# A change to a kernel

A Trainium2 kernel in raw Bass. Each change is traced through the code before it is run; then its result is given, and at the end why.

## The inputs

From the reference program:

~~~python
D_MODEL = 1024
BATCH = 1
SEQ = 256
DEPTH = 2
HEAD_DIM = 64
HG_HEADS = 4
HG_WIDTH = HG_HEADS * HEAD_DIM
HG_CHUNK = 64
ATT_HEADS = 8
ATT_KV_HEADS = 2
ATT_WIDTH = ATT_HEADS * HEAD_DIM
ATT_KV_WIDTH = ATT_KV_HEADS * HEAD_DIM
WINDOW = 128
ROPE_THETA = 10000.0
SG_GROUPS = 4
SG_WIDTH = SG_GROUPS * HEAD_DIM
SG_CHUNK = 128
MIX_WIDTH = HG_WIDTH + ATT_WIDTH + SG_WIDTH
IN_SPLITS = (HG_WIDTH, HG_WIDTH, HG_WIDTH, HG_WIDTH,
             ATT_WIDTH, ATT_KV_WIDTH, ATT_KV_WIDTH,
             SG_WIDTH, SG_WIDTH)
IN_WIDTH = sum(IN_SPLITS)
D_FF = 2816
PLE_DIM = 256
N_NORMS = 8
EPS = 1e-6
MASK_VALUE = -1e30
LB_FLOOR = 1e-30
N_META = 16
N_A_LAYERS = DEPTH // 2
N_B_LAYERS = DEPTH - N_A_LAYERS
CONV_W = 3
N_HEADS = 8
QK_NOPE_DIM = 128
QK_ROPE_DIM = 64
V_DIM = 128
Q_RANK = 384
KV_RANK = 256
Q_BLOCK = 128
N_GROUPS = 8
EXPERTS_PER_GROUP = 8
N_EXPERTS = N_GROUPS * EXPERTS_PER_GROUP
TOP_K_IN_GROUP = 2
D_EXPERT = 256
EXPERT_BLOCK = 128
NORM_EPS = 1e-6
def setup_inputs(seed=0):
    out = dict(first_inputs(seed))
    for name, value in second_inputs(seed + 1).items():
        if name != "x":
            out[name + "_2"] = value
    return out
def setup_inputs(seed=0):
    import zlib
    import numpy as np
    out = dict(_drawn_inputs(seed))
    spreads = {}
    factors = {'attn_sinks': 4.041,
     'norm_mix_g_2': 3.59,
     'norm_ffn_g_2': 3.805,
     'kv_norm_g_2': 8.0,
     'ckv_norm_g_2': 8.0,
     'cq_norm_g_2': 8.0,
     'final_norm_g_2': 2.827}
    for name, (base, spread) in spreads.items():
        noise = np.random.default_rng([zlib.crc32(name.encode()), seed]).standard_normal(out[name].shape)
        drawn = base * np.exp(spread * noise) if base else spread * noise
        out[name] = __import__('jax').numpy.asarray(drawn.astype(out[name].dtype))
    for name, factor in factors.items():
        out[name] = (out[name] * factor).astype(out[name].dtype)
    return out
~~~

## The kernel

This version passes the check below. Parts that the changes do not touch are left out, as marked.

~~~python
from contextlib import ExitStack
import numpy as np
import concourse.bass as bass
from concourse import mybir
F32 = mybir.dt.float32
I32 = mybir.dt.int32
ALU = mybir.AluOpType
ACT = mybir.ActivationFunctionType
AX = mybir.AxisListType
P = 128
D = 1024
KD = D // P
SEQ = 256
DEPTH = 2
META = 16
T2 = META + SEQ
EPS = 1e-6
SLOTS = 4
# ... lines 19 to 26 left out
NE = 64
BLK = 32
TOPK = 2
GROUP = SLOTS
MAX_BLOCKS = NE + (T2 * TOPK) // BLK
MAX_GROUPS = -(-MAX_BLOCKS // GROUP)
# ... lines 33 to 43 left out
def const_table():
# ... lines 45 to 53 left out
    put("ident", (p == c))
# ... lines 55 to 110 left out
ARENA = 12288
# ... lines 112 to 204 left out
class MoeSemaphores:
    def __init__(self, sem):
# ... lines 207 to 213 left out
        self.xgT_ready = sem("xgT_ready")
        self.hid_turned = sem("hid_turned")
        self.hidT_ready = sem("hidT_ready")
        self.silu = sem("silu")
        self.hidden = sem("hidden")
        self.y_copied = sem("y_copied")
        self.weights_ready = sem("weights_ready")
        self.dn_loaded = sem("dn_loaded")
        self.dn_used = sem("dn_used")
        self.combined = sem("combined")
        self.added = sem("added")
def build(nc, A, out):
    ctx = ExitStack()
    with ctx:
        def sb(name, shape, dt=F32):
            return ctx.enter_context(nc.sbuf_tensor(name, shape, dt))
        S = Semaphores(lambda name: ctx.enter_context(nc.semaphore(name)))
# ... lines 231 to 242 left out
        arena = sb("arena", [P, ARENA])
        PS = ctx.enter_context(nc.psum_tensor("PS", [P, 8, 512], F32))
# ... lines 245 to 250 left out
        ident = cst("ident")
# ... lines 252 to 261 left out
        posi = small[:, 106:108].bitcast(I32)
# ... lines 263 to 270 left out
        tables = arena[:, 12032:12288]
# ... lines 272 to 279 left out
        def take(at, shape):
            n = int(np.prod(shape))
            assert at + n <= ARENA, (at, shape)
            v = arena[:, at:at + n]
# ... lines 284 to 309 left out
        rprod = arena[:, 11264:12288]
# ... lines 311 to 372 left out
        def tile2(v):
            return v.rearrange("p (a b) -> p a b", a=2)
# ... lines 375 to 389 left out
        HALF = KD // 2
        M = [MoeSemaphores(lambda name: ctx.enter_context(nc.semaphore(f"moe{i}_{name}"))) for i in range(DEPTH)]
        cb = take(0, [2, 2, T2])
        zp = take(1088, [2, T2 + 2])
        cy = take(1636, [2, T2])
        convT = take(2180, [KD, T2])
        rb3, rb3sq = arena[:, 4400:4400 + T2], arena[:, 4672:4672 + T2]
        diag3 = take(4944, [3, P])
        strips = take(5328, [2, 512])
        conv_out_a = take(6352, [10, 512])
        conv_out_b = rowsf[:, 1024:4096].rearrange("p (k n) -> p k n", k=6)
        def conv_out(n, k):
            if n == 0:
                return conv_out_a[:, k, :]
            return conv_out_a[:, 8 + k, :] if k < 2 else conv_out_b[:, k - 2, :]
        wr = take(11704, [KD, NG + NE])
        gk = arena[:, 12280:12288]
        lg2 = take(576, [3, NG + NE])
        r8 = [take(800 + 24 * i, [3, 8]) for i in range(10)]
        r1 = [arena[:, 1044 + 4 * i:1047 + 4 * i] for i in range(12)]
        e1, e2, msel, rsel, ta, tb = [take(1100 + 192 * i, [3, NE]) for i in range(6)]
        e12 = take(1100, [2, 3, NE])
        tab = take(1868, [2, 3, NE])
        rank6, slot6, over6, extra6 = [arena[:, 3280 + 6 * i:3286 + 6 * i].rearrange("p (a t) -> p a t", a=2) for i in range(4)]
        sums = take(1100 + 192 * 2, [5, NE])
        thr = take(2252, [NE, 8])
        nextra, xend, xstart, first_slot, extra_slot = [arena[:, 2764 + 64 * i:2828 + 64 * i] for i in range(5)]
        dg = arena[:, 8800:8864]
        endcol = arena[:, 3148:3149]
# ... lines 419 to 424 stand in the diff
        oh1, onehot = take(3312, [3, P]), take(3696, [3, P])
        xgT = take(4400, [KD, P])
        sl = arena[:, 5424:5680]
        hid2 = arena[:, 5680:5936]
        hidT = take(5936, [2, P])
        ysb = arena[:, 6704:7728]
        weightsT = arena[:, 7728:7728 + T2]
        weights_, weights1 = take(8000, [3, P]), take(8400, [3, P])
        wgt = {i: arena[:, 10800 + 4 * i:10803 + 4 * i] for i in range(2)}
        lat = take(0, [3, KV_RANK + ROPE2 + Q_RANK])
        ckvT = take(2112, [2, T2])
        cqT = take(2656, [3, T2])
        krT = arena[:, 3472:3472 + T2]
        qrT = take(3744, [NH2 // 2, T2])
        val = take(4832, [3, NH2 * P])
        qr = take(7904, [3, NH2 * ROPE2])
        qro = take(9440, [3, NH2 * ROPE2])
        kro = take(10976, [3, 2, ROPE2])
        knT, qnT = xT2, xT
        prob = [take(0, [4, T2]), take(1088, [4, T2])]
        probT = [take(7904, [4, 3, P]), take(9440, [4, 3, P])]
        STEPS = [(t, hf) for t in range(3) for hf in range(2)]
        def keys(t):
            return {0: (META + P, [0, 2]), 1: (T2, [0, 1, 2]), 2: (META, [2])}[t]
        def mla_weights(sp, groups):
            def load(n, slot, parts):
                for dst, src in parts:
# ... lines 452 to 458 stand in the diff
                    load(0, 0, [(dkv, A["w_dkv_2"].rearrange("(k p) f -> p k f", p=P)),
                                (dq[:, 0:4], A["w_dq_2"][0].rearrange("(k p) f -> p k f", p=P)[:, 0:4]),
                                (dq[:, 4:8], A["w_dq_2"][0].rearrange("(k p) f -> p k f", p=P)[:, 4:8])])
                elif j == 1:
                    src, dst = A["w_ukv_2"].rearrange("(k p) f -> p k f", p=P), slot_w(1, 2, 2 * D)
                    load(1, 1, [(dst[:, k:k + 1], src[:, k:k + 1]) for k in range(2)])
                elif j == 2:
                    src, dst = A["w_uq_2"][0].rearrange("(k p) f -> p k f", p=P), slot_w(2, 3, 1536)
                    load(2, 2, [(dst[:, k:k + 1], src[:, k:k + 1]) for k in range(3)])
            wo = A["w_o_2"][0].rearrange("(k p) f -> p k f", p=P)
            load(3, 3, [(slot_w(3, KD, 512)[:, a:a + 4], wo[:, a:a + 4, 0:512]) for a in (0, 4)])
            sp.wait_ge(S.mla_down_done, 1)
            load(4, 0, [(slot_w(0, KD, 512)[:, a:a + 4], wo[:, a:a + 4, 512:1024]) for a in (0, 4)])
        MLA_LOADS = [3, 2, 3, 2, 2]
        def mla_down_views():
            return (ring[:, 0, 0:KD * 320].rearrange("p (k f) -> p k f", k=KD),
                    ring[:, 0, KD * 320:KD * 704].rearrange("p (k f) -> p k f", k=KD))
        def mla_pe(pe, turn):
            mm = nc.tensor.matmul
            for t in range(2):
                for n in range(2):
                    h2_turn(2, t, n, 4 + 2 * t + n, 2 * t + n + 1)
            h2_turn(2, 2, 0, 3, 5)
            dkv, dq = mla_down_views()
            pe.wait_ge(S_mla[0], 16 * MLA_LOADS[0])
            for t in range(3):
                pe.wait_ge(S.h2T_vec, H2T_VEC[2] + (2 * t + 2 if t < 2 else 5))
                dense_rows(xT2, dkv, t, t, 320, KD)
                pe.wait_ge(S.h2T_act, H2T_ACT[2] + min(2 * t + 2, 4))
# ... lines 488 to 490 left out
            for t in range(3):
                w = META if t == 2 else P
                for bank, c0 in ((3, 0), (4, P), (5, 320), (6, 320 + P), (7, 320 + 2 * P)):
                    nc.tensor.transpose(PS[:, bank, xcol(t)], lat[0:w, t, c0:c0 + P], ident[0:w, 0:w])
                last = nc.tensor.transpose(PS[:, 0, xcol(t)], kro[0:w, t].rearrange("p a b -> p (a b)"), ident[0:w, 0:w])
# ... lines 496 to 529 left out
            for pair in range(NH2 // 2):
                b = bank_of(n)
                for t in range(3):
                    w = META if t == 2 else P
                    last = nc.tensor.transpose(PS[:, b, xcol(t)], qro[0:w, t, pair * P:(pair + 1) * P], ident[0:w, 0:w])
# ... lines 535 to 552 left out
            def outputs(s):
# ... lines 554 to 556 left out
                for i in range(4):
                    for c in pieces:
                        ck = META if c == 2 else P
                        last = nc.tensor.transpose(PS[0:ck, b + i, c * P:c * P + w], prob[s % 2][0:w, i, xcol(c)], ident[0:w, 0:w])
# ... lines 561 to 578 left out
        def mla_act(act):
# ... lines 580 to 597 left out
            def copy(dst, w, cols_):
                nonlocal n
                act.wait_ge(S.mla_products, n + 1)
                a_.activation(dst, PS[0:w, n % 8, 0:cols_], ACT.Copy).then_inc(S.mla_copied, 1)
# ... lines 602 to 614 left out
            for s, (t, hf) in enumerate(STEPS):
# ... lines 616 to 623 left out
                if nx:
                    a_.activation(probT[s % 2][:, :, 0:nx, :], PS[:, b:b + 4, 0:nx * P].rearrange("p i (c q) -> p i c q", q=P), ACT.Copy)
                a_.activation(probT[s % 2][0:META, :, 2, 0:w], PS[0:META, b:b + 4, 2 * P:2 * P + w], ACT.Copy).then_inc(S.mla_probsT, 1)
# ... lines 627 to 710 left out
        def second_weights(sp, load):
# ... lines 712 to 716 left out
            sp.wait_ge(S.h_upd, 9)
            for a, b in ((0, 3), (3, 6), (6, 8)):
                sp.dma_start(conv_out_a[:, a:b], w[:, a:b, 0:512]).then_inc(S.final_loaded, 16)
            sp.dma_start(conv_out_a[:, 8:10], w[:, 0:2, 512:1024]).then_inc(S.final_loaded, 16)
            for a, b in ((2, 5), (5, 8)):
                sp.dma_start(conv_out_b[:, a - 2:b - 2], w[:, a:b, 512:1024]).then_inc(S.final_loaded, 16)
            groups = experts(sp, 0)
            mla_weights(sp, groups)
            experts(sp, 1)
        def experts(sp, i):
            def part(e, j, n):
                src = A["expert_parts"][i][e]
                return sp.dma_start(ring[:, j, PART * n:PART * (n + 1)], src[:, n].rearrange("o p w -> p (o w)"))
            def gate_up(e, j, half):
                part(e, j, half).then_inc(gu_loaded[i][half], 16)
            def down(e, j):
                part(e, j, 2).then_inc(M[i].dn_loaded, 16)
            for half in range(2):
                for j in range(GROUP):
                    if half == 0:
                        sp.wait_ge(slot_free[i][j], 1)
                    gate_up(slice(j, j + 1), j, half)
            for j in range(GROUP):
                down(slice(j, j + 1), j)
            sp.wait_ge(M[i].routed, 1)
            groups = sp.value_load(ng[0:1, 0:1], min_val=NE // GROUP, max_val=MAX_GROUPS)
            with sp.Fori(1, groups) as g:
                es = [sp.value_load(eid[0:1, bass.ds(g * GROUP + j, 1)], min_val=0, max_val=NE - 1) for j in range(GROUP)]
                for half in range(2):
# ... lines 746 to 752 stand in the diff
        def second_pool(pool, rstd, power):
            for r in range(28, 34):
                rstd(r, 3)
            for t in range(2):
                power(34 + t, rs[:, t:t + 1], ms[:, t:t + 1], 1)
        H2_HALF = {1: 0, 2: 5, 3: 10, 4: 15}
        H2_TURNED = {0: 0, 1: 5, 2: 10, 3: 15}
        H2T_ACT = {0: 0, 1: 3, 2: 6, 3: 10}
        H2T_VEC = {0: 0, 1: 2, 2: 4, 3: 9}
        def h2_copied(b, turned_at, t, n, bank, gain):
            act = nc.scalar
            act.wait_ge(S.h2_turned, H2_TURNED[b] + turned_at)
            for k in range(4):
                last = act.activation(xT[:, 4 * n + k, xcol(t)], PS[:, bank, k * P:(k + 1) * P], ACT.Copy,
                                      scale=gain[:, 4 * n + k:4 * n + k + 1])
            last.then_inc(S.h2T_act, 1)
        def h2_square(b, half_at, t, n):
            act = nc.scalar
            if half_at is not None:
                act.wait_ge(S.h2_half, H2_HALF[b] + half_at)
            pr, c = (META, slice(0, D)) if t == 2 else (P, slice(512 * n, 512 * n + 512))
            return act.activation(xn[0:pr, t, c], h[0:pr, t, c], ACT.Square, scale=1.0 / 32, accum_out=ssq[0:pr, n, t:t + 1])
        def meta_copied(dve, b, turned_at, bank, outs):
            dve.wait_ge(S.h2_turned, H2_TURNED[b] + turned_at)
            for dst, gain in outs:
                last = nc.vector.tensor_tensor(dst[:, :, 0:META], PS[:, bank, 0:KD * META].rearrange("p (k w) -> p k w", w=META),
                                               gain.unsqueeze(2).to_broadcast([P, KD, META]), ALU.mult)
            last.then_inc(S.h2T_vec, 1)
        def last_quarter(dve, b, turned_at, gain):
# ... lines 782 to 788 left out
        def h2_turn(b, t, n, bank, half_at):
# ... lines 790 to 792 left out
            if t == 2:
                for k in range(KD):
                    last = pe.transpose(PS[:, bank, k * META:(k + 1) * META], h[0:META, 2, k * P:(k + 1) * P], ident[0:META, 0:META])
            else:
                for k in range(4):
                    last = pe.transpose(PS[:, bank, k * P:(k + 1) * P], h[:, t, (4 * n + k) * P:(4 * n + k + 1) * P], ident)
            last.then_inc(S.h2_turned, 1)
        def out_projection(pe, i, src, w, slots):
# ... lines 801 to 806 left out
            def logits(t, ks=range(KD)):
                r = META if t == 2 else P
                for k in ks:
                    last = mm(PS[0:r, 4, t * (NG + NE):(t + 1) * (NG + NE)], lhsT=xT[:, k, xcol(t)], rhs=wr[:, k, :],
# ... lines 811 to 851 left out
        def out_act(act, i, gain):
            b = 2 * i + 1
            act.wait_ge(S.strips_done, 4 * i + 4)
            nc.scalar.activation(strips, PS[:, 4:6, :], ACT.Copy).then_inc(S.strips_copied, 1)
# ... lines 856 to 863 left out
        def out_vec(dve, i, gain):
# ... lines 865 to 871 left out
            v_.tensor_tensor(tile2(h[0:META, 2, :]), tile2(h[0:META, 2, :]), PS[0:META, 6:8, :], ALU.add).then_inc(S.h2_half, 1)
# ... lines 873 to 884 left out
            for t in range(2):
                act.wait_ge(S.h_half, 16 * DEPTH + 2 * t + 2)
                for n in range(2):
                    h2_square(0, None, t, n)
            h2_square(0, None, 2, 0).then_inc(S.h2_sq, 1)
            moe_act(act, 0, 29)
            mla_act(act)
            moe_act(act, 1, 33)
            for t in range(2):
                act.wait_ge(S.h2_half, H2_HALF[4] + t + 1)
                a_.activation(xn[:, t, :], h[:, t, :], ACT.Square, scale=1.0 / 32, accum_out=ssq[:, 0, t:t + 1]).then_inc(S.h2_sq, 1)
        def router_loads(act, i):
            with nc.allow_non_contiguous_dma(reason="short rows"):
                act.dma_start(wr[:, :, 0:NG], A["w_grp_2"][i].rearrange("(k p) f -> p k f", p=P)).then_inc(M[i].router_loaded, 16)
                act.dma_start(gk, A["norm_ffn_g_2"][i].rearrange("(p k) -> p k", k=KD)).then_inc(M[i].router_loaded, 16)
            act.dma_start(wr[:, :, NG:], A["w_exp_2"][i].rearrange("(k p) f -> p k f", p=P)).then_inc(M[i].router_loaded, 16)
        def moe_act(act, i, r):
            a_ = nc.scalar
            out_act(act, i, cols("norm_ffn_g_2", 8, 8 * i))
            act.wait_ge(S.rstd_ready, r + 1)
            act.drain()
            for t in range(3):
                w = META if t == 2 else P
                last = a_.activation(xn[0:w, t, :].rearrange("p (k c) -> p k c", k=KD),
                                     h[0:w, t, :].rearrange("p (c k) -> p k c", k=KD), ACT.Copy, scale=rs[0:w, t:t + 1])
            last.then_inc(S.xn2_ready, 1)
            act.wait_ge(M[i].vec_step, 1)
            a_.activation(r8[2], r8[1], ACT.Exp).then_inc(M[i].act_step, 1)
            act.wait_ge(M[i].vec_step, 2)
# ... lines 914 to 920 stand in the diff
                act.wait_ge(M[i].hidden, g + 1)
                a_.activation(sl, PS[:, 2, 0:DE], ACT.Silu).then_inc(M[i].silu, 1)
# ... lines 923 to 930 stand in the diff
            gain = cols("norm_mix_g_2", 8)
            meta_copied(dve, 0, 3, 4, [(xT, gain)])
            last_quarter(dve, 0, 5, gain)
            h2_rstd(dve, 0, 28)
            for t in range(3):
                w = META if t == 2 else P
                last = v_.tensor_scalar(diag3[0:w, t, 0:w], ident[0:w, 0:w], rs[0:w, t:t + 1], None, ALU.mult)
            last.then_inc(S.diag_ready, 1)
            dve.wait_ge(S.r_done, 3 * DEPTH + 1)
            v_.tensor_copy(rb3, PS[:, 7, 0:T2])
            settle()
            v_.tensor_tensor(rb3sq, rb3, rb3, ALU.mult)
            settle()
            for x in range(KD):
                b = x % 2
                dve.wait_ge(S.conv_products, x + 1)
                v_.tensor_tensor(cb[:, b, 1, :], PS[:, 3 * b + 1, 0:T2], rb3sq, ALU.mult)
                v_.tensor_tensor(cb[:, b, 0, :], PS[:, 3 * b, 0:T2], rb3, ALU.mult)
                settle()
                v_.tensor_tensor(zp[:, b, 2:], cb[:, b, 1, :], PS[:, 3 * b + 2, 0:T2], ALU.mult)
                settle()
                w = [cols("conv_w_2", 1, 8 * k + x) for k in range(3)]
                v_.tensor_scalar(cy[:, b, :], zp[:, b, 0:T2], w[0], None, ALU.mult)
                settle()
                for k in (1, 2):
                    v_.scalar_tensor_tensor(cy[:, b, :], zp[:, b, k:k + T2], w[k], cy[:, b, :], ALU.mult, ALU.add)
                    settle()
                v_.tensor_tensor(convT[:, x, :], cy[:, b, :], cb[:, b, 0, :], ALU.mult).then_inc(S.conv_ready, 1)
            moe_vec(dve, 0, 29)
# ... lines 960 to 968 left out
        def moe_vec(dve, i, r):
# ... lines 970 to 977 left out
            v_.tensor_scalar(first_slot, iota[:, 0:NE], float(BLK), None, ALU.mult)
# ... lines 979 to 998 left out
            for t in range(3):
                w = META if t == 2 else P
                v_.tensor_scalar(lg2[0:w, t, :], PS[0:w, 4, t * (NG + NE):(t + 1) * (NG + NE)], rs[0:w, t:t + 1], None, ALU.mult)
# ... lines 1002 to 1035 left out
            v_.tensor_tensor(tab, e12, first_slot.unsqueeze(1).unsqueeze(1).to_broadcast([P, 2, 3, NE]), ALU.mult)
            settle()
            v_.tensor_reduce(slot6, tab, AX.X, ALU.add)
            settle()
            rank = PS[:, 6, 0:192].rearrange("p (t e) -> p t e", t=3).unsqueeze(1).to_broadcast([P, 2, 3, NE])
            dve.wait_ge(M[i].pe_step, 2)
            v_.tensor_tensor(tab, e12, rank, ALU.mult)
            settle()
            v_.tensor_reduce(rank6, tab, AX.X, ALU.add)
            settle()
            v_.tensor_scalar(over6, rank6, float(BLK), float(BLK * MAX_BLOCKS), ALU.is_ge, ALU.mult)
            v_.tensor_tensor(pos.rearrange("p (a t) -> p a t", a=2), rank6, slot6, ALU.add)
            settle()
            v_.tensor_tensor(pos.rearrange("p (a t) -> p a t", a=2), pos.rearrange("p (a t) -> p a t", a=2), over6, ALU.add)
            settle()
            first_selection()
            cnt = PS[:, 6, 192:256]
            v_.tensor_tensor(thr, cnt.unsqueeze(2).to_broadcast([P, NE, 8]),
                             cst("block_starts").unsqueeze(1).to_broadcast([P, NE, 8]), ALU.is_gt)
            settle()
            v_.tensor_reduce(nextra, thr, AX.X, ALU.add)
            settle()
            v_.tensor_tensor_scan(xend, cst("ones")[:, 0:NE], nextra, 0.0, ALU.mult, ALU.add)
            settle()
            v_.tensor_tensor(dg, xend, ident[:, 0:NE], ALU.mult)
            v_.tensor_scalar(cmpk, iota[:, 0:8], float(GROUP), xend[:, NE - 1:NE], ALU.mult, ALU.is_lt)
            settle()
            v_.tensor_reduce(endcol, dg, AX.X, ALU.add)
            v_.tensor_reduce(ngf, cmpk, AX.X, ALU.add)
            settle()
            v_.tensor_scalar(cmpe[0:NE, :], iota[0:NE, 0:32], endcol[0:NE, :], None, ALU.is_ge).then_inc(M[i].vec_step, 1)
            v_.tensor_scalar(ngf, ngf, float(NE // GROUP), None, ALU.add)
# ... lines 1068 to 1073 stand in the diff
                settle()
                first_selection()
            def weights():
                for t in range(3):
                    v_.tensor_scalar(weights_[:, t, :], iota, pos[:, t:t + 1], wgt[0][:, t:t + 1], ALU.is_equal, ALU.mult)
                    v_.tensor_scalar(weights1[:, t, :], iota, pos[:, 3 + t:4 + t], wgt[1][:, t:t + 1], ALU.is_equal, ALU.mult)
                settle()
                v_.tensor_tensor(weights_, weights_, weights1, ALU.add).then_inc(M[i].weights_ready, 1)
            def add_outputs(g):
                for t in range(3):
                    w = META if t == 2 else P
                    dve.wait_ge(M[i].combined, 3 * g + t + 1)
                    v_.tensor_tensor(tile2(h[0:w, t, :]), tile2(h[0:w, t, :]), PS[0:w, 6:8, :], ALU.add).then_inc(M[i].added, 1)
            def gathered(n, only=None):
                for half in range(2) if only is None else (only,):
                    ks = slice(HALF * half, HALF * half + HALF)
                    dve.wait_ge(M[i].selected, 2 * n + half + 1)
                    v_.tensor_tensor(xgT[:, ks], PS[:, half, :].rearrange("p (k w) -> p k w", w=P),
                                     gk[:, ks].unsqueeze(2).to_broadcast([P, HALF, P]), ALU.mult).then_inc(M[i].xgT_ready, 1)
            gathered(0, 0)
            dve.wait_ge(M[i].pe_step, 3)
            v_.tensor_scalar(eid[:, NE:NE + 32], PS[:, 7, 0:32], float(NE - 1), None, ALU.min).then_inc(M[i].routed, 1)
            dve.wait_ge(M[i].act_step, 2)
            v_.tensor_reduce(r1[6], r8[2], AX.X, ALU.add)
            v_.tensor_scalar(r1[7], r1[4], 1.0, None, ALU.add)
            settle()
            v_.tensor_tensor(r1[6], r1[6], r1[7], ALU.mult)
            settle()
            v_.reciprocal(wgt[0], r1[6])
            settle()
            v_.tensor_tensor(wgt[1], wgt[0], r1[4], ALU.mult)
            gathered(0, 1)
            v_.memset(ysb, 0.0)
            v_.memset(weightsT, 0.0)
            settle()
            dve.sem_inc(M[i].hidden, 1)
            dve.sem_inc(M[i].added, 1)
            v_.scalar_tensor_tensor(extra_slot, xstart, float(BLK), first_slot, ALU.mult, ALU.subtract)
            settle()
            v_.tensor_scalar(extra_slot, extra_slot, float(BLK * (NE - 1)), None, ALU.add)
            settle()
            v_.tensor_tensor(tab, e12, extra_slot.unsqueeze(1).unsqueeze(1).to_broadcast([P, 2, 3, NE]), ALU.mult)
            v_.tensor_scalar(over6, rank6, float(BLK), None, ALU.is_ge)
            settle()
            v_.tensor_reduce(extra6, tab, AX.X, ALU.add)
            v_.tensor_tensor(pos.rearrange("p (a t) -> p a t", a=2), rank6, slot6, ALU.add)
            settle()
            v_.tensor_tensor(extra6, extra6, over6, ALU.mult)
            settle()
            v_.tensor_tensor(pos.rearrange("p (a t) -> p a t", a=2), pos.rearrange("p (a t) -> p a t", a=2), extra6, ALU.add)
# ... lines 1124 to 1139 stand in the diff
                    for n in range(2):
                        c = slice(512 * n, 512 * n + 512)
                        v_.tensor_tensor(h[:, t, c], h[:, t, c], PS[:, banks + n, :], ALU.add).then_inc(S.h2_half, 1)
                else:
                    w = META if t == 2 else P
                    v_.tensor_tensor(tile2(h[0:w, t, :]), tile2(h[0:w, t, :]), PS[0:w, banks:banks + 2, :],
                                     ALU.add).then_inc(S.h2_half, 1)
        def second_pe(pe, turn, loaded, dense):
            mm = nc.tensor.matmul
            for u, (t, n) in enumerate(((0, 0), (0, 1), (2, 0), (1, 0), (1, 1))):
                if t < 2:
                    pe.wait_ge(S.h_half, 16 * DEPTH + 2 * t + n + 1)
                h2_turn(0, t, n, 2 * t + n, None)
            pe.wait_ge(S.h2T_act, 3)
            pe.wait_ge(S.h2T_vec, 2)
            for x in range(KD):
                slot, j, b = x // 2, x % 2, x % 2
                w = ring[:, slot, :].rearrange("p (s k f) -> p s k f", s=3, k=KD)
                if j == 0:
                    loaded(16, slot)
                if x >= 2:
                    pe.wait_ge(S.conv_ready, x - 1)
                for s in range(3):
                    for k in range(KD):
                        last = mm(PS[:, 3 * b + s, 0:T2], lhsT=w[:, s, k, j * P:(j + 1) * P], rhs=xT[:, k, :],
                                  start=k == 0, stop=k == KD - 1)
                    if x == 0 and s == 1:
                        pe.wait_ge(S.diag_ready, 3 * DEPTH + 1)
                        for t in range(3):
# ... lines 1169 to 1184 left out
                last = nc.tensor.matmul(PS[0:rows_, bank, at:at + width], lhsT=src[:, k, xcol(t)], rhs=w[:, k, 0:width],
                                        start=k == 0, stop=k == kk - 1)
            return last
        def moe_pe(pe, i):
            mm = nc.tensor.matmul
            def warm(n):
                for _ in range(n):
                    mm(PS[:, 5, :], lhsT=ident, rhs=const[:, WARM:WARM + 512], start=True, stop=True)
            warm(9)
            pe.wait_ge(M[i].vec_step, 3)
            mm(PS[:, 6, 192:256], lhsT=cst("ones"), rhs=sums[:, 4, :], start=True, stop=True)
            mm(PS[:, 6, 0:64], lhsT=cst("before"), rhs=msel[:, 0, :], start=True, stop=True)
            mm(PS[:, 6, 64:192], lhsT=cst("before"), rhs=sums[:, 1:3, :], start=True, stop=False)
            last = mm(PS[:, 6, 64:192], lhsT=cst("ones"), rhs=sums[:, 0:4:3, :], start=False, stop=True)
            last.then_inc(M[i].pe_step, 1)
            warm(4)
            def select(n, half):
                if half == 0:
                    pe.wait_ge(M[i].onehot_ready, n)
                for k in range(HALF * half, HALF * half + HALF):
                    for t in range(3):
                        w = META if t == 2 else P
                        last = mm(PS[:, half, (k % HALF) * P:(k % HALF + 1) * P], lhsT=xn[0:w, t, k * P:(k + 1) * P],
                                  rhs=onehot[0:w, t, :], start=t == 0, stop=t == 2)
                last.then_inc(M[i].selected, 1)
            pe.wait_ge(S.xn2_ready, i + 1)
            select(1, 0)
            pe.wait_ge(M[i].vec_step, 4)
            mm(PS[:, 7, 0:32], lhsT=cst("ones")[0:NE, :], rhs=cmpe[0:NE, :], start=True, stop=True).then_inc(M[i].pe_step, 1)
# ... lines 1214 to 1231 stand in the diff
                    for k in range(HALF * half, HALF * half + HALF):
                        for j in range(GROUP):
                            last = mm(PS[BLK * j:BLK * (j + 1), 2, :], lhsT=xgT[:, k, j * BLK:(j + 1) * BLK],
                                      rhs=gu[j][:, k, :], start=k == 0, stop=k == KD - 1)
# ... lines 1236 to 1253 stand in the diff
                    for f in range(2):
                        for j in range(GROUP):
# ... lines 1256 to 1264 stand in the diff
        def _(sp):
            sp.dma_start(const[:, 0:CONST_FIRST], A["const_table"][:, 0:CONST_FIRST]).then_inc(S.const_loaded, 16)
            sp.dma_start(gT1[:, :], A["norm_gains"].rearrange("l n (k c) -> (l n k) c", c=P)).then_inc(S.const_loaded, 16)
            sp.dma_start(h[:, 0:2, :], x_in).then_inc(S.h_loaded, 16)
            def load(use, slot, parts):
                assert len(parts) == 3
                sp.wait_ge(unit_free[slot], use + 1)
                for dst, src in parts:
                    sp.dma_start(dst, src).then_inc(unit_loaded[slot], 16)
            def load_first(parts):
                for (dst, src), counted in zip(parts, (unit_loaded[0], unit_loaded[0], S.final_loaded)):
                    sp.dma_start(dst, src).then_inc(counted, 16)
            def kparts(slot, w, c0, n, splits=(0, 3, 6, 8)):
                dst = slot_w(slot, KD, n)
                src = w.rearrange("o (k p) f -> p (o k) f", p=P)
                return [(dst[:, a:b, :], src[:, a:b, c0:c0 + n]) for a, b in zip(splits, splits[1:])]
            def ff_parts(slot, gu, down, u):
                g = gu.rearrange("o (k p) f -> p (o k) f", p=P)
                v = ring[:, slot, 0:4096].rearrange("p (s k f) -> p s k f", s=2, k=KD)
                dn = ring[:, slot, 4096:6144].rearrange("p (j n) -> p j n", j=2)
                return [(v[:, 0], g[:, :, bass.ds(u * 256, 256)]),
                        (v[:, 1], g[:, :, bass.ds(u * 256 + D_FF, 256)]),
                        (dn, down[:, bass.ds(u * 256, 256), :].rearrange("o (j p) n -> p (o j) n", p=P))]
            def ffn(l, u0, gu, down):
                gu, down = A[gu][bass.ds(l, 1)], A[down][bass.ds(l, 1)]
                first = l == u0 == 0
                if first:
                    load_first(ff_parts(0, gu, down, 0))
                    for u in range(1, SLOTS):
                        load(0, u, ff_parts(u, gu, down, u))
                with sp.Fori(int(first), FF_UNITS // SLOTS) as it:
# ... lines 1296 to 1322 left out
            second_weights(sp, load)
            for t in range(2):
                sp.wait_ge(S.out_ready, t + 1)
                sp.dma_start(out.rearrange("o (t p) d -> p (o t) d", p=P)[:, t:t + 1, :], xn[:, t:t + 1, :]).then_inc(S.out_stored, 16)
            sp.wait_ge(S.out_stored, 32)
        @block.gpsimd
        def _(pool):
# ... lines 1330 to 1337 left out
            for l in range(DEPTH):
                pool.wait_ge(S.h_upd, 4 * l + 1)
                pool.sem_inc(S.pad, 1)
# ... lines 1341 to 1366 left out
        def _(act):
            a_ = nc.scalar
            def h_copied(q, g0):
                for t, n in ((0, 0), (0, 1), (1, 0)):
                    act.wait_ge(S.h_turned, 4 * q + 2 * t + n + 1)
                    for k in range(4):
                        last = a_.activation(xT[:, 4 * n + k, xcol(t)], PS[:, 2 * t + n, k * P:(k + 1) * P], ACT.Copy,
# ... lines 1374 to 1385 left out
            def ffn(m):
# ... lines 1387 to 1397 left out
                with act.Fori(1 if m == 0 else 0, (FT - 2) // 4) as it:
                    for k in range(4):
                        one(4 * it + 2 + k, 2 + k)
            def mixer(l):
                NV = 21
                def copied(i, dst, src, t):
                    act.wait_ge(S.z_done, 8 * l + max(i, 2))
                    a_.activation(dst, src, ACT.Copy, scale=rsh[:, t:t + 1]).then_inc(S.z_copied, 1)
# ... lines 1406 to 1412 left out
                def q_turned(t):
                    act.wait_ge(S.qk_turned, 3 * l + 2 + t)
                    a_.activation(qkT[:, 0:4, t * P:(t + 1) * P], PS[:, 5 + t, :].rearrange("p (j n) -> p j n", n=P),
                                  ACT.Copy).then_inc(S.qkT_ready, 1)
# ... lines 1417 to 1427 left out
                def probs_copied(i):
                    act.wait_ge(S.probs_turned, 3 * l + i + 1)
                    b = (0, 5, 0)[i]
                    a_.activation(pT_[i].rearrange("p j q -> p (j q)") if i == 0 else pT_[i].rearrange("p j c q -> p (j c q)"),
                                  PS[:, b:b + 2, :].rearrange("p a b -> p (a b)"), ACT.Copy).then_inc(S.probsT_ready, 1)
                def att_copied(n):
                    act.wait_ge(S.attn_done, 2 * l + n + 1)
                    a_.activation(xT[:, 2:6, xcol(n)], PS[:, 3 + n, :].rearrange("p (j q) -> p j q", q=P),
                                  ACT.Copy).then_inc(S.attT_ready, 1)
# ... lines 1437 to 1461 left out
                a_.activation(qkT[:, 4, :], PS[:, 7, 0:256], ACT.Copy).then_inc(S.qkT_ready, 1)
# ... lines 1463 to 1487 left out
            def p_copied(l):
                act.wait_ge(S.p_turned, l + 1)
                a_.activation(pleT, PS[:, 7, :].rearrange("p (k t) -> p k t", k=2), ACT.Copy).then_inc(S.pT_ready, 1)
# ... lines 1491 to 1542 left out
        def _(dve):
# ... lines 1544 to 1605 left out
            def spread(n, bank):
                for t in range(2):
                    last = v_.tensor_scalar(diag[:, t, :], ident, rsh[:, t:t + 1], None, ALU.mult)
# ... lines 1609 to 1612 left out
            def ffn(m):
# ... lines 1614 to 1624 left out
                with dve.Fori(0, (FT - 2) // 4) as it:
                    for k in range(4):
                        one(4 * it + 2 + k, 2 + k)
            def mixer(l):
# ... lines 1629 to 1671 left out
                def gathered(i):
                    settle()
                    dve.wait_ge(S.hgrn_pe, 10 * l + 1 + i)
                    b = 2 * (i % 2)
                    if i == 0:
                        v_.tensor_copy(att10, PS[:, b:b + 2, 0:256].rearrange("p a (c n) -> p a c n", c=2))
                    else:
                        dve.sem_inc(S.pad, 1)
                        m = cst("levels")[:, (i - 1) * P:i * P].bitcast(I32)
                        v_.copy_predicated(att.rearrange("p a b c q -> p (a b c) q"), m.unsqueeze(1).to_broadcast([P, 8, P]),
                                           PS[:, b:b + 2, :].rearrange("p a (c q) -> p (a c) q", q=P))
# ... lines 1683 to 1733 left out
                for i in range(8):
# ... lines 1735 to 1743 left out
                    if i:
                        gathered(i - 1)
                dve.drain().then_inc(S.hgrn_vec, 1)
                scored(0)
                gathered(7)
                dve.drain().then_inc(S.hgrn_vec, 1)
                gathered(8)
# ... lines 1751 to 1806 left out
            dve.sem_inc(S.h_half, 4)
# ... lines 1808 to 1839 left out
        def _(pe):
            mm = nc.tensor.matmul
            def turn():
                for t in range(3):
                    pe.wait_ge(S.xn_ready, 2 * DEPTH + t + 1)
                    w = META if t == 2 else P
                    for k in range(KD):
                        o = (PS[:, 2 * t + k // 4, (k % 4) * P:(k % 4) * P + P] if t < 2
                             else PS[:, 4, k * w:(k + 1) * w])
                        last = nc.tensor.transpose(o, xn[0:w, t, k * P:(k + 1) * P], ident[0:w, 0:w])
                    last.then_inc(S.xn_turned, 1)
                pe.wait_ge(S.xT_ready, 2 * DEPTH + 1)
            def h_turn(q):
                for t in range(2):
                    for n in range(2):
                        pe.wait_ge(S.h_half, 4 * q + 2 * t + n + 1)
                        for k in range(4):
                            last = nc.tensor.transpose(PS[:, 2 * t + n, k * P:(k + 1) * P],
                                                       h[:, t, (4 * n + k) * P:(4 * n + k + 1) * P], ident)
# ... lines 1859 to 1869 left out
            def ffn(l, m, u0, n, with_p=False):
# ... lines 1871 to 1884 left out
                def down_part(local, t, n, first=False, final=False):
                    slot, j = (u0 + local // 2) % SLOTS, local % 2
                    w = ring[:, slot, 4096:6144].rearrange("p (j n) -> p j n", j=2)
                    return mm(PS[:, 2 * t + n, :], lhsT=hid[:, j, t * P:(t + 1) * P],
                              rhs=w[:, j, n * 512:(n + 1) * 512], start=first, stop=final,
# ... lines 1890 to 1902 left out
                with pe.Fori(0, 2) as it:
# ... lines 1904 to 1916 left out
                down_part(FT - 1, 0, 0, final=True).then_inc(S.y_done, 1)
                down_part(FT - 1, 0, 1, final=True).then_inc(S.y_done, 1)
                down_part(FT - 2, 1, 0)
                down_part(FT - 1, 1, 0, final=True).then_inc(S.y_done, 1)
                down_part(FT - 2, 1, 1).then_inc(S.down_done, 1)
                down_part(FT - 1, 1, 1, final=True).then_inc(S.y_done, 1)
# ... lines 1923 to 1928 left out
            def mixer(l):
# ... lines 1930 to 1980 left out
                def k_turn():
                    pe.wait_ge(S.roped, 3 * l + 1)
                    for t in range(2):
                        last = nc.tensor.transpose(PS[:, 7, t * P:(t + 1) * P], rot[:, t, 512:640], ident)
                    last.then_inc(S.qk_turned, 1)
                def q_turn(t):
                    pe.wait_ge(S.roped, 3 * l + 2 + t)
                    for j in range(4):
                        last = nc.tensor.transpose(PS[:, 5 + t, j * P:(j + 1) * P], rot[:, t, j * P:(j + 1) * P], ident)
# ... lines 1990 to 2004 left out
                def probs_turn(i):
# ... lines 2006 to 2008 left out
                    for n in range(8):
                        last = nc.tensor.transpose(PS[:, b + n // 4, (n % 4) * P:(n % 4 + 1) * P], p[:, n * P:(n + 1) * P], ident)
# ... lines 2011 to 2021 left out
                def rows_turn(n):
                    pe.wait_ge(S.xn_ready, 2 * l + n + 1)
                    for k in range(2):
                        for t in range(2):
                            c0 = 768 * n + k * P
                            last = nc.tensor.transpose(PS[:, 5 + n, k * 256 + t * P:k * 256 + (t + 1) * P],
                                                       xn[:, t, c0:c0 + P], ident)
# ... lines 2029 to 2059 left out
                for g in range(4):
                    last = nc.tensor.transpose(PS[:, 3, g * P:(g + 1) * P], sgw[:, g, :], ident)
# ... lines 2062 to 2109 left out
            def p_turn(l):
# ... lines 2111 to 2113 left out
                for t in range(2):
                    for k in range(2):
                        last = nc.tensor.transpose(PS[:, 7, k * 256 + t * P:k * 256 + (t + 1) * P], pv[:, t, k * P:(k + 1) * P], ident)
# ... lines 2117 to 2137 left out
            for f in unit_free:
                pe.sem_inc(f, 1)
            pe.wait_ge(S.const_loaded, 32)
            nc.tensor.transpose(PS[:, 4, 0:P], gT1[:, :], ident).then_inc(S.rowsT_done, 1)
            for l in range(DEPTH):
# ... lines 2143 to 2145 left out
                if l == 0:
                    pe.wait_ge(S.small_loaded, SMALL_LOADS)
                    nc.tensor.transpose(PS[:, 7, 0:n_rows2], gT2[0:n_rows2, :], ident[0:n_rows2, 0:n_rows2]).then_inc(S.rowsT_done, 1)
# ... lines 2149 to 2177 left out
~~~

## The check

Each version is built for the chip and then run in the instruction-level simulator with its race detector on. The run must end, and the outputs must be finite and agree with the reference within bounds. A version can fail by a data race, a semaphore race, a deadlock, NaN or inf, wrong values, a read of memory that it has not written, or a refusal by the build. The simulator fills memory that was never written with NaN and refuses most reads of bytes that still belong to an earlier tile.

## Change 1, to the kernel above

~~~diff
--- before.py
+++ after.py
@@ -419,6 +419,7 @@
         cmpe = arena[:, 3152:3184]
         eid = arena[:, 3184:3280].bitcast(I32)
         ng = arena[:, 3150:3151].bitcast(I32)
+        ng_last = arena[:, 3151:3152].bitcast(I32)
         pos = arena[:, 3304:3310]
         cmpk = arena[:, 3140:3148]
         ngf = arena[:, 3149:3150]
@@ -452,7 +453,7 @@
                     sp.dma_start(dst, src).then_inc(S_mla[n], 16)
             for half in range(2):
                 sp.wait_ge(gu_used[0][half], groups * GROUP)
-            sp.wait_ge(M[0].dn_used, groups * GROUP)
+            sp.wait_ge(M[0].dn_used, groups * 2 * GROUP)
             for j in range(SLOTS):
                 if j == 0:
                     dkv, dq = mla_down_views()
@@ -746,7 +747,7 @@
                     sp.wait_ge(gu_used[i][half], g * GROUP)
                     for j in range(GROUP):
                         gate_up(bass.ds(es[j], 1), j, half)
-                sp.wait_ge(M[i].dn_used, g * GROUP)
+                sp.wait_ge(M[i].dn_used, g * 2 * GROUP)
                 for j in range(GROUP):
                     down(bass.ds(es[j], 1), j)
             return groups
@@ -914,7 +915,7 @@
             a_.activation(r1[4], r1[3], ACT.Exp).then_inc(M[i].act_step, 1)
             act.wait_ge(M[i].routed, 1)
             groups = act.value_load(ng[0:1, 0:1], min_val=NE // GROUP, max_val=MAX_GROUPS)
-            act.sem_inc(M[i].y_copied, 1)
+            act.sem_inc(M[i].y_copied, 2)
             act.preload_act_table_set("silu_and_others")
             with act.Fori(0, groups) as g:
                 act.wait_ge(gu_used[i][1], g * GROUP + GROUP)
@@ -923,8 +924,9 @@
                 act.wait_ge(M[i].hid_turned, g + 1)
                 a_.activation(weightsT, PS[:, 4, 0:T2], ACT.Copy)
                 a_.activation(hidT, PS[:, 3, 0:2 * P].rearrange("p (f c) -> p f c", f=2), ACT.Copy).then_inc(M[i].hidT_ready, 1)
-                act.wait_ge(M[i].dn_used, g * GROUP + GROUP)
-                a_.activation(tile2(ysb), PS[:, 4:6, :], ACT.Copy).then_inc(M[i].y_copied, 1)
+                for n in range(2):
+                    act.wait_ge(M[i].dn_used, g * 2 * GROUP + GROUP * (n + 1))
+                    a_.activation(ysb[:, 512 * n:512 * n + 512], PS[:, 4 + n, :], ACT.Copy).then_inc(M[i].y_copied, 1)
         def second_vec(dve, rstd, turned):
             v_, settle = nc.vector, dve.drain
             v_.memset(zp[:, :, 0:2], 0.0)
@@ -1068,6 +1070,7 @@
             v_.tensor_copy(eid[:, 0:NE], iota[:, 0:NE])
             settle()
             v_.tensor_copy(ng, ngf)
+            v_.tensor_scalar(ng_last, ngf, -1.0, None, ALU.add)
             v_.tensor_tensor(xstart, xend, nextra, ALU.subtract)
             def selection():
                 v_.tensor_scalar(pos, pos, -float(P), None, ALU.add)
@@ -1124,16 +1127,22 @@
             settle()
             dve.wait_ge(M[i].routed, 1)
             groups = dve.value_load(ng[0:1, 0:1], min_val=NE // GROUP, max_val=MAX_GROUPS)
+            final = dve.value_load(ng_last[0:1, 0:1], min_val=NE // GROUP - 1, max_val=MAX_GROUPS - 1)
             dve.wait_ge(S.xn2_ready, i + 1)
-            with dve.Fori(0, groups) as g:
-                dve.wait_ge(M[i].y_copied, g + 1)
+            def group(g, is_last):
+                dve.wait_ge(M[i].y_copied, 2 * g + 2)
                 weights()
                 settle()
-                selection()
+                if not is_last:
+                    selection()
                 dve.wait_ge(M[i].silu, g + 1)
                 v_.tensor_tensor(hid2, sl, PS[:, 2, DE:2 * DE], ALU.mult).then_inc(M[i].hidden, 1)
                 add_outputs(g)
-                gathered(g + 1)
+                if not is_last:
+                    gathered(g + 1)
+            with dve.Fori(0, final) as g:
+                group(g, False)
+            group(final, True)
             for t, banks in ((0, 6), (1, 0), (2, 2))[0:3 - i]:
                 dve.wait_ge(M[i].combined, 3 * groups + t + 1)
                 if i == 0 and t < 2:
@@ -1214,18 +1223,28 @@
             select(1, 1)
             pe.wait_ge(M[i].routed, 1)
             groups = pe.value_load(ng[0:1, 0:1], min_val=NE // GROUP, max_val=MAX_GROUPS)
+            final = pe.value_load(ng_last[0:1, 0:1], min_val=NE // GROUP - 1, max_val=MAX_GROUPS - 1)
             def combine(n, t, bank=6):
                 w = META if t == 2 else P
-                if t == 0:
-                    pe.wait_ge(M[i].y_copied, n + 1)
                 if bank == 6:
                     pe.wait_ge(M[i].added, 3 * n + t + 1)
                 for c in range(2):
+                    if t == 0:
+                        pe.wait_ge(M[i].y_copied, 2 * n + c + 1)
                     last = mm(PS[0:w, bank + c, :], lhsT=weightsT[:, P * t:P * t + w], rhs=ysb[:, c * 512:(c + 1) * 512],
                               start=True, stop=True)
                 last.then_inc(M[i].combined, 1)
             gu = [ring[:, j, 0:2 * PART].rearrange("p (k w) -> p k w", k=KD) for j in range(GROUP)]
-            with pe.Fori(0, groups) as g:
+            def hidden_turn(g):
+                pe.wait_ge(M[i].hidden, g + 2)
+                for f in range(2):
+                    last = nc.tensor.transpose(PS[:, 3, f * P:(f + 1) * P], hid2[:, f * P:(f + 1) * P], ident)
+                pe.wait_ge(M[i].weights_ready, g + 1)
+                for t in range(3):
+                    w = META if t == 2 else P
+                    last = nc.tensor.transpose(PS[:, 4, P * t:P * t + w], weights_[0:w, t, :], ident[0:w, 0:w])
+                last.then_inc(M[i].hid_turned, 1)
+            def group(g, is_last):
                 for half in range(2):
                     pe.wait_ge(M[i].xgT_ready, 2 * g + half + 1)
                     pe.wait_ge(gu_loaded[i][half], g * 64 + 64)
@@ -1236,18 +1255,13 @@
                             if k % HALF == HALF - 1:
                                 last.then_inc(gu_used[i][half], 1)
                 combine(g, 0)
-                select(g + 2, 0)
+                if not is_last:
+                    select(g + 2, 0)
                 combine(g, 1)
-                select(g + 2, 1)
+                if not is_last:
+                    select(g + 2, 1)
                 combine(g, 2)
-                pe.wait_ge(M[i].hidden, g + 2)
-                for f in range(2):
-                    last = nc.tensor.transpose(PS[:, 3, f * P:(f + 1) * P], hid2[:, f * P:(f + 1) * P], ident)
-                pe.wait_ge(M[i].weights_ready, g + 1)
-                for t in range(3):
-                    w = META if t == 2 else P
-                    last = nc.tensor.transpose(PS[:, 4, P * t:P * t + w], weights_[0:w, t, :], ident[0:w, 0:w])
-                last.then_inc(M[i].hid_turned, 1)
+                hidden_turn(g)
                 pe.wait_ge(M[i].hidT_ready, g + 1)
                 pe.wait_ge(M[i].dn_loaded, g * 64 + 64)
                 for n in range(2):
@@ -1256,9 +1270,11 @@
                             w = ring[:, j, 4096:6144].rearrange("p (f n) -> p f n", f=2)
                             last = mm(PS[BLK * j:BLK * (j + 1), 4 + n, :], lhsT=hidT[:, f, j * BLK:(j + 1) * BLK],
                                       rhs=w[:, f, n * 512:(n + 1) * 512], start=f == 0, stop=f == 1)
-                            if n == f == 1:
+                            if f == 1:
                                 last.then_inc(M[i].dn_used, 1)
-            pe.wait_ge(M[i].xgT_ready, 2 * groups + 2)
+            with pe.Fori(0, final) as g:
+                group(g, False)
+            group(final, True)
             for t, bank in ((0, 6), (1, 0), (2, 2))[0:3 - i]:
                 combine(groups, t, bank)
         @block.sync
~~~

### Trace

1. Hunks in order.
 - `ng_last = arena[:, 3151:3152].bitcast(I32)`: new one-column int.
 - `mla_weights`, `experts`: the `dn_used` thresholds double.
 - `moe_act`: seed `y_copied` becomes 2; the `ysb` copy splits into two halves (banks 4 and 5), each waiting on `dn_used` and incrementing `y_copied`.
 - `moe_vec`: `ng_last` is written; `final` is loaded; the loop body becomes `group(g, is_last)` with the last trip peeled, without `selection()` and `gathered()`; the `y_copied` wait becomes `2 * g + 2`.
 - `moe_pe`: the same peel; `combine` waits on `y_copied` per half; `hidden_turn` is factored out; `dn_used` rises for each (n, j); `pe.wait_ge(M[i].xgT_ready, 2 * groups + 2)` goes.

2. Does column 3151 belong to somebody? Printed neighbours: `cmpk` 3140:3148, `endcol` 3148, `ngf` 3149, `ng` 3150, `cmpe` 3152:3184. The five rows from 2764 end at 3084; `eid` starts at 3184. Across phases, `convT` (2180 to 4356) and `cqT` (2656 to 3472) cover it, but they cover `ng` at 3150 as well. `ng_last` is read only by `value_load` on DVE and PE before their group loops, and the MLA writes follow PE products issued after those loops. `convT` is consumed by the projection whose results feed the routing. No live overlap is printed.

3. Who writes `ng_last` before its reads? `v_.tensor_scalar(ngf, ngf, float(NE // GROUP), None, ALU.add)`, then `settle()`, then `tensor_copy(ng, ngf)` and `tensor_scalar(ng_last, ngf, -1.0, None, ALU.add)`. The drain orders the read of `ngf`. Fp32 in, int32 out on the Vector engine has the form of `eid[:, NE:NE + 32]`, also a `tensor_scalar` into int32, and values 15 to 20 convert exactly. The `routed` increment rides a later DVE instruction, the `eid` minimum; DVE is a strict FIFO, and the Trainium skill's vector engine page says the next operation starts only when the pipe has emptied, apart from instructions that are not held. Its warning concerns same-engine reads with no semaphore; PE's reader waits on `routed`, and DVE's own load comes after several `settle()` calls and its `routed` wait.

4. Are the bounds right? `MAX_BLOCKS` = 64 + 544//32 = 81 and `MAX_GROUPS` = 21. `ng` lies in 16..21, so `final` lies in 15..20, matching `NE // GROUP - 1` and `MAX_GROUPS - 1`. The loop runs g = 0..final-1, then `group(final, True)`: `groups` trips in total, the same as ACT's `Fori(0, groups)`. Using a loaded value in a wait after a loop already occurs as `3 * groups + t + 1`.

5. `dn_used` by hand. Order is n, then f, then j; each f == 1 increments, so n=0 yields 4 and n=1 reaches 8. ACT at g=0 waits 4 then 8; at g=7, 60 then 64; at g=15, 124 then 128. SP waits `g * 2 * GROUP`: 8 before loading the down parts of group 1, after all four slots served both n. A total of 8*groups meets `groups * 2 * GROUP` in `mla_weights`. A partial count of 4 on SP would let it overwrite a slot in use, but every printed SP wait is a multiple of 8.

6. Could ACT now collide with PE in PSUM? ACT reads bank 4 while PE writes bank 5 for n=1. The Trainium skill's PSUM page puts collisions at bank × quadrant between two engines, so different banks are clean. Bank 4 is filled by n=0 only after `hidT_ready`, which follows ACT's `weightsT` copy from bank 4. The next writer of bank 4 is `hidden_turn(g+1)`, after `combine(g+1, 0)` has waited for both halves.

7. `y_copied` by hand. Seed 2, plus 2 per group: 2g+4 after group g. `combine(0, 0)` waits 1 and 2, met by the seed; its zeroed `ysb` is ordered by `added` >= 1, whose `sem_inc` follows the memsets and `settle()`. `combine(1, 0)` waits 3 and 4, `combine(15, 0)` 31 and 32, and `combine(16, 0)` with groups=16 waits 33 and 34, final value 34. Can c=0 run while ACT writes half 1? It reads `ysb[0:512]`, ACT writes 512:1024, and `weightsT` was written earlier on ACT. Only ACT increments this semaphore, in program order. DVE's `2 * g + 2` at g=1 is 4, both halves of group 0, equivalent to its former full-copy wait.

8. Does ACT overwrite `ysb` or `weightsT` before PE has read them? ACT writes `weightsT` for g after `hid_turned` g+1, issued behind `combine(g, 2)`; matmuls complete in program order, so the increment covers those reads. `ysb` is later still, behind `dn_used`.

9. The removed wait. What did `xgT_ready` >= 2*groups+2 protect? `combine(groups, 1, 0)` writes banks 0 and 1, which DVE's `gathered(groups)` used to read. That gather is now absent. Counting: `gathered(0, 0)` and `gathered(0, 1)` give 2; `gathered(g+1)` for g=0..groups-2 adds 2(groups-1): total 2*groups. PE's last group waits 2*final+2 = 2*groups, met exactly, so no stall. That same wait shows DVE's last read of banks 0 and 1 finished before the tail combine. Left in place, the removed wait could never have been met.

10. Tail bank 2/3: `combine(groups, 2, 2)` writes bank 2, read by ACT's `silu` and DVE's `hid2`, covered by `hidden` >= g+2 in `hidden_turn`; bank 3, read by the `hidT` copy, by `hidT_ready`. Tail banks 6/7 wait `added` 3*groups+1.

11. Do the select pairs still match? DVE's selection in trip g makes one-hot number g+2, consumed by `select(g + 2, half)`; both sides skip only at g=final. DVE `gathered(g+1)` waits `selected` up to 2g+4, which `select(g+2)` supplies; group final needs `xgT` number `groups-1`, gathered at trip final-1. `pos` stays unshifted at the end, and its next use is recomputed in the next layer, whose semaphores are separate.

12. In the last DVE trip, `weights(); settle()` is followed directly by the `silu` wait, the `hid2` write and `add_outputs`. `hid2` reuse is safe: `y_copied` 2g+2 implies the previous transposes ran. `weights_ready` g+1 and `hidden` g+2 (seed 1) are reached. `hidden_turn` keeps both old waits, so refactoring loses none.

13. Weighing. No threshold falls short, no read lacks a writer and no bank is shared in time on the printed lines. The riskiest new access is PE's tail write to banks 0 and 1 without its former wait, closed by `pe.wait_ge(M[i].xgT_ready, 2 * g + half + 1)` at g=final. Residual doubt rests on left-out lines that might use the old counts. The forecast is that the version passes.

Verdict before the run: it passes the check (chance of passing: 88 in 100).

### Result

The version passed the check.

## Why change 1 passed

A near version failed with a data race:

~~~text
RaceCondition: Single-core race (core 0)
READ(arena) without proper synchronization with prior op WRITE(arena) which is Activation instruction #499, but this READ is only synchronized with Activation instructions through #498.
Prior Instruction I-1753 : ACT Activation wait:S[moe0_hid_turned]>=R[Activation_tmp_1748] out=[dt.float32@arena_set+7728:[[12288, 128], [1, 272]]] in=[dt.float32@PS_set+2048:[[4096, 128], [1, 272]], 0, 1, 0] func=ActivationFunctionType.Copy 
[cut]
~~~

From that version to this one:

~~~diff
--- before.py
+++ after.py
@@ -1259,11 +1259,8 @@
                     select(g + 2, 0)
                 combine(g, 1)
-                if is_last:
-                    hidden_turn(g)
-                    combine(g, 2)
-                else:
+                if not is_last:
                     select(g + 2, 1)
-                    combine(g, 2)
-                    hidden_turn(g)
+                combine(g, 2)
+                hidden_turn(g)
                 pe.wait_ge(M[i].hidT_ready, g + 1)
                 pe.wait_ge(M[i].dn_loaded, g * 64 + 64)
~~~

The place most easily broken is the reuse of `weightsT`. ACT overwrites it for group g with `a_.activation(weightsT, PS[:, 4, 0:T2], ACT.Copy)` once `hid_turned` reaches g+1. `combine(g, 2)` still has to read columns 256 to 271 of the previous group's weights.

The passing version issues `combine(g, 2)` and then `hidden_turn(g)`, in the last group too. The increment rides on the last transpose of `hidden_turn`. The Trainium skill's tensor engine page states that matmuls complete in program order, so reaching g+1 implies that the combine has finished reading.

The near version swapped the two under `if is_last:`. The increment could then release ACT while `combine(final, 2)` was still to come. Its message names the write: I-1753, waiting on `moe0_hid_turned`, out at `arena` column 7728 for 272 columns, in from `PS` element 2048, which is bank 4 (4*512). The message does not name the unsynchronised read; it is likely the `lhsT=weightsT[:, P * t:P * t + w]` of that combine. In the other groups the near version already kept the combine first.

The deciding rule is that a buffer's release must follow its last read. It comes from the code; the message confirms it.

On a chip. No chip run of this version is shown, and a pass in the simulator leaves that open.

The trace in hindsight. Step 8 decided it: it closes the `weightsT` reuse on "issued behind `combine(g, 2)`", the very order the near version reversed. Recounted: `y_copied` ends at 2+2*16 = 34 for 16 groups, `dn_used` gains 8 a group, and `xgT_ready` ends at 2*`groups`, as steps 5, 7 and 9 have them. Step 13 ranked the tail write to banks 0 and 1 as riskiest, and that access is closed too. Step 2's account of `convT` and step 11's count of one-hots rest partly on left-out lines; the pass settles these for the simulator run.

To carry over. When a peeled last trip reorders calls on one engine, check for each increment inside them which buffer it lets another engine overwrite, and that every read of the old contents is issued before it.
